# A change to a kernel

A Trainium2 kernel in raw Bass for eight cores. Each change is traced through the code before it is run; then its result is given, and at the end why.

## The inputs

From the reference program:

~~~python
D_MODEL = 2048
BATCH = 2
SEQ = 4096
DEPTH = 1
CHUNK = 64
N_MEM = 256
EPS = 1e-6
NEG = -1e30
MLA_HEADS = 8
MLA_NOPE = 128
MLA_ROPE = 64
MLA_V = 128
MLA_QLORA = 512
MLA_KVLORA = 256
MLA_WIDTH = MLA_HEADS * MLA_V
ROPE_THETA = 10000.0
QUERY_BLOCK = 128
SWA_HEADS = 8
SWA_KV_HEADS = 2
SWA_HEAD_DIM = 64
SWA_WIDTH = SWA_HEADS * SWA_HEAD_DIM
SWA_KV_WIDTH = SWA_KV_HEADS * SWA_HEAD_DIM
WINDOW = 128
WINDOW_CHUNKS = WINDOW // CHUNK
SWA_BLOCK = 128
MEM_HEADS = 4
MEM_HEAD_DIM = 128
MEM_WIDTH = MEM_HEADS * MEM_HEAD_DIM
MIX_WIDTH = MLA_WIDTH + SWA_WIDTH + MEM_WIDTH
N_BUCKETS = 32
MAX_DISTANCE = 128
IN_SIZES = (
    MLA_QLORA,
    MLA_KVLORA,
    MLA_ROPE,
    MLA_WIDTH,
    SWA_WIDTH,
    SWA_KV_WIDTH,
    SWA_KV_WIDTH,
    SWA_WIDTH,
    MEM_WIDTH,
    MEM_WIDTH,
)
IN_WIDTH = 4160
kernel_name = "hybrid_mla_swa_sink_memory_block"
def setup_inputs(seed: int = 0) -> dict:
    key = jax.random.key(seed)
    ks = jax.random.split(key, 16)
    f32 = jnp.float32
    def nrm(k, shape, scale):
        return jax.random.normal(k, shape, f32) * scale
    def gain(k, shape):
        return 1.0 + 0.05 * jax.random.normal(k, shape, f32)
    return {
        "x": jax.random.normal(ks[0], (BATCH, SEQ, D_MODEL), f32),
        "mem": jax.random.normal(ks[1], (BATCH, N_MEM, D_MODEL), f32),
        "norm_in": gain(ks[2], (DEPTH, D_MODEL)),
        "w_in": nrm(ks[3], (DEPTH, D_MODEL, IN_WIDTH), D_MODEL ** -0.5),
        "norm_q": gain(ks[4], (DEPTH, MLA_QLORA)),
        "norm_kv": gain(ks[5], (DEPTH, MLA_KVLORA)),
        "w_uq": nrm(ks[6], (DEPTH, MLA_QLORA, MLA_HEADS * (MLA_NOPE + MLA_ROPE)), MLA_QLORA ** -0.5),
        "w_ukv": nrm(ks[7], (DEPTH, MLA_KVLORA, MLA_HEADS * (MLA_NOPE + MLA_V)), MLA_KVLORA ** -0.5),
        "attn_sinks": nrm(ks[8], (DEPTH, SWA_HEADS), 0.5),
        "rel_bias": nrm(ks[9], (N_BUCKETS, SWA_HEADS), 0.5),
        "norm_mem": gain(ks[10], (DEPTH, D_MODEL)),
        "w_mem_kv": nrm(ks[11], (DEPTH, D_MODEL, 2 * MEM_WIDTH), D_MODEL ** -0.5),
        "w_out": nrm(ks[12], (DEPTH, MIX_WIDTH, D_MODEL), MIX_WIDTH ** -0.5),
        "norm_final": gain(ks[13], (D_MODEL,)),
    }
~~~

## The kernel

This version passes the check below. Parts that the changes do not touch are left out, as marked.

~~~python
import contextlib
import numpy as np
import concourse.bass as bass
import concourse.mybir as mybir
from concourse.bass_utils import run_bass_kernel_spmd
F32 = mybir.dt.float32
BF16 = mybir.dt.bfloat16
I32 = mybir.dt.int32
AF = mybir.ActivationFunctionType
ALU = mybir.AluOpType
D = 2048
S = 4096
# ... lines 13 to 24 left out
SRC = {"cq": 0, "zA": 4, "zS": 12, "zM": 16, "qs": 20, "qm": 24, "mk": 0, "mv": 4}
FIXED = {"xs0_0": 0, "xs0_1": 8192, "xs0_2": 16384, "xs0_3": 24576, "wkv": 32768, "wpe": 49152, "gv": 51200, "ones": 51360}
OUT = ((-2, 0, 0, 0), (0, 0, 1, 1), (0, 0, 1, 1), (0, 0, 1, 1))
SLOTS = {"w": 5, "z": 3, "ze": 3, "pm": 2, "pms": 2, "pw": 4, "rin": 2, "sq": 2, "vT": 2, "vmT": 2,
         "pmb": 9, "p2": 4, "acc": 1, "accb": 1, "rim": 1, "qu": 2, "xo": 3, "junk": 2, "sv": 2, "xl": 4}
def split4(t0, n):
    out = []
    while n > 0:
        out.append((t0, min(4, n)))
        t0, n = t0 + 4, n - 4
    return out
def tiles_of(role):
    t0, n = ROLES[role]
    s = t0 // 128
    return s, (t0 + n + 127) // 128 - s
def units_of(role):
    s, n = tiles_of(role)
    own = split4(s, n) if n != 9 else [(s, 4), (s + 4, 3), (s + 7, 2)]
    rest = split4(0, s)
    return own, rest[-1:] + rest[:-1]
def on_vector(n):
    return (n + 151) / 960.0 + .06
def on_vector_bf16(n):
    return (n / 2.0 + 100) / 960.0 + .06
def on_scalar(n):
# ... lines 50 to 59 stand in the diff
        self.s, self.n = tiles_of(role)
        self.t0, self.NT = ROLES[role]
        self.own, self.rest = units_of(role)
        self.units = self.own + self.rest
        self.no, self.nu = len(self.own), len(self.units)
        self.T = [k * 128 for _, k in self.units]
        e = self.t0 + self.NT
        self.qo = [max(0, self.t0 - 128 * t) for t, _ in self.own]
        self.TQ = [min(128 * (t + k), e) - max(128 * t, self.t0) for t, k in self.own]
        self.O0 = [sum(self.TQ[:u]) for u in range(self.no)]
        self.KO = [sum(self.T[:u]) for u in range(self.nu + 1)]
        self.off = 1 if self.s else 0
        n = (self.NT + 127) // 128
        self.tiles = list(range(n)) if self.NT % 128 == 0 else list(range(n - 3)) + [n - 1, n - 3, n - 2]
        self.list = {e: [] for e in ENGINES}
        self.busy = {e: [(0.0, PARTED[role])] if e in ("act", "dve") else [] for e in ENGINES}
        self.line = {"sp": BEGIN, "pool": BEGIN}
        self.now = PARTED[role]
        self.seq = 0
        self.bank = {}
        self.before = {}
        self.empty = [(0.0, ())] * 8
        self.held = [False] * 8
        self.coming = []
        self.size, self.span, self.first = {}, {}, {}
        self.landed, self.drawn = {}, {}
        self.end = {}
        self.ahead, self.mem, self.spread, self.nh, self.gates, self.late, self.copy = TUNE[role]
# ... lines 88 to 93 left out
    def slot(self, eng, ready, dur, keep=True):
        l = self.busy[eng]
# ... lines 96 to 105 left out
    def lives(self, on, a, b, eng, op):
        for name in on:
            x, y = self.span.get(name, (a, b))
            self.span[name] = (min(a, x), max(b, y))
            self.first[name, eng] = min(self.first.get((name, eng), (a, self.seq, op)), (a, self.seq, op))
    def put(self, eng, ready, op, dur, on=(), ticks=1):
        s = self.slot(eng, ready, dur)
        self.seq += 1
        self.list[eng].append((s, self.seq, op, ticks))
        self.lives(on, s, s + dur, eng, op)
        self.end[op] = s + dur + LATE
        return s + dur + LATE
    def load(self, eng, ready, op, sem, on=(), n=1, mb=0.0, more=0.0):
        s = self.slot(eng, ready, .06 * n if eng == "sp" else .5 * n)
        self.seq += 1
        self.list[eng].append((s, self.seq, op, 0))
        self.drawn[op] = (sem, n)
        a = max(s + .9, self.line[eng]) if mb else s + .9
        both = max(0.0, self.line["pool" if eng == "sp" else "sp"] - a)
        d = mb * MB_US
        t = a + (2 * d if 2 * d <= both else d + both / 2) + .1 * n + more
        if mb:
            self.line[eng] = t
        self.lives(on, s, t + 1.4, eng, op)
        self.end[op] = t + 1.4
# ... lines 131 to 137 left out
    def take(self, n, job):
# ... lines 139 to 142 left out
        for i in range(b, b + n):
            self.held[i] = True
            self.before.setdefault(job, []).extend(self.empty[i][1])
# ... lines 146 to 151 left out
    def pe(self, job, cost, on=(), ready=0.0):
# ... lines 153 to 157 left out
        self.end[job] = self.now + .2
# ... lines 159 to 169 left out
    def run(self, jobs):
        jobs = list(jobs)
        while jobs:
            self.due()
            pick, best, shut = 0, None, set()
            for i, j in enumerate(jobs[:self.ahead]):
                if j[3] in shut:
                    continue
                shut.add(j[3])
# ... lines 179 to 203 left out
        T = self.T[u] if u < self.no else 512
# ... lines 205 to 212 left out
    def cut(self, u):
        return (self.T[u] // 128 + 1) // 2 * 128
# ... lines 215 to 219 left out
    def squares(self, u, key=0.0):
        qt, T = "qt_%d" % (u % 2), self.T[u]
        t2 = self.end.get(("stat", u - 2), 0.0)
        for i in range(8):
# ... lines 224 to 232 left out
            if i:
                t = max(t, self.end.get(("fold", n // 7, n % 7 + 1), 0.0))
# ... lines 235 to 243 left out
        T = self.T[u]
# ... lines 245 to 252 left out
    def latent_sq(self, u, b, t):
        n = self.buf("s2", [128, 2, 512], BF16)
        t = max(t, self.end.get(("lat", u - 1), 0.0))
# ... lines 256 to 262 left out
    def stat(self, u, T):
        if u != "m" and u > self.no and not (("ku", u - 1) in self.end and ("lt", u - 1) in self.end):
# ... lines 265 to 271 left out
        if u != "m" and u > self.no:
            ready = max(t, self.end.get(("ku", u - 1), 0.0), self.end.get(("vT", u - 1), 0.0))
        t = self.put("act", ready, ("r", u), 2 * on_scalar(T), [rn], 2)
        if u != "m":
            self.put("dve", t - on_scalar(T), ("e", u), on_vector(T), [self.en(u)])
# ... lines 277 to 282 left out
    def banded_kv(self, u, b, b2, t):
# ... lines 284 to 287 left out
        T = self.T[u] if u < self.no else 128
        vt = self.buf(self.ring("vT", u), [128, 512], BF16)
        t1 = self.put("dve", t, ("kT", u), on_vector(T), ["kT", self.rn(u)])
        t2 = self.put("dve", t, ("vT", u), on_vector(T), [vt, self.rn(u)])
# ... lines 292 to 294 left out
    def turn_v(self, u):
# ... lines 296 to 299 left out
        t = self.put("dve", t, ("vv", u), on_vector(128 * n), ["vv"])
        self.give(b, 1, t, ("dve", ("vv", u)))
    def lat(self, u, pair):
        T = self.T[u]
# ... lines 304 to 308 left out
        t = self.put("dve", max(t, self.end["e", u], self.end.get(("kvn", u - 1), 0.0)), ("lt", u), on_vector(T), [n, self.en(u)])
# ... lines 310 to 312 left out
        t = self.put("dve", t, ("kvn", u), 2 * on_vector(T), [n, k, "gv"], 2)
        self.give(pair, 2, t, ("dve", ("kvn", u)))
    def kvr(self, u, g):
        job = ("kvr", u, g)
        if g == 0:
            self.take(2, job)
        t = self.pe(job, 16 * columns(self.T[u]), self.xn(u) + ["wkv"], max(self.end["x", u, 1], self.wk_end))
        if g == 1:
            self.latent_sq(u, self.bank["kvr", u, 0][0], t)
    def swr(self, u):
        job = ("swr", u)
        b, b2 = self.take(1, job), self.take(1, job)
        t = self.pe(job, 32 * columns(128), self.xn(u) + ["wkv"])
        self.banded_kv(u, b, b2, t)
    def kpe(self, u):
        job = ("kpe", u)
        b = self.take(1, job)
        c = self.cut(u)
        cs = self.buf("cs_%d" % (u % 2), [128, 2, 256], F32)
        self.load("sp", max(0.0, self.now - 6, self.end.get(("rope", u - 2), 0.0)), ("cs", u), "cs%d" % (u % 2), [cs], 1, .125)
        t = self.pe(job, 16 * columns(c), self.xn(u) + ["wpe" if u < self.no else "wpr"],
                    self.end["wpe",] if u < self.no else self.end["wpr",])
        ku, kw = self.buf("ku_%d" % (u % 2), [128, 256], F32), self.buf("kw_%d" % (u % 2), [128, 256], F32)
        kx, ky = self.buf("kpx%d" % u, [128, c], BF16), self.buf("kpy%d" % u, [128, c], BF16)
        t = max(t, self.end["r", u], self.end.get(("rope", u - 2), 0.0))
        t = self.put("dve", t, ("ku", u), on_vector(c) + on_vector(self.T[u] - c), [ku, self.rn(u)], 2)
# ... lines 339 to 345 stand in the diff
        if self.stat_wait == u + 1 and ("ku", u) in self.end and ("lt", u) in self.end:
            self.at(self.end["ku", u], lambda: self.stat(u + 1, self.T[u + 1]))
    def chunk(self, kind, c):
        if (kind, c) not in self.chunks:
            self.chunks.append((kind, c))
        return self.chunks.index((kind, c))
    def fetch_w(self, key):
        j = self.fetched
        if j < 36:
            n = self.buf(self.ring("w", j), [128, 16, 128], BF16)
            self.load("pool", key, ("w", j), "w%d" % (j % SLOTS["w"]), [n], 1, 1.0)
            self.fetched += 1
    def w_there(self, kind, c):
        j = self.chunks.index((kind, c)) if (kind, c) in self.chunks else len(self.chunks)
        return self.end.get(("w", j), 1e9)
    def gate_there(self, kind, c, u):
        if kind == "zM":
            return self.end.get(("mo", self.mems.index((c, u))), 1e9) - 8
        if kind == "zS":
            return self.end.get(("so", max(x for x in range(self.n) if self.band(x)[0] == u)), 1e9) - 8
        return 0.0
    def proj(self, kind, c, u):
        j = self.chunk(kind, c)
        T = self.TQ[u]
        job = (kind, c, u)
        b = self.take(1, job)
        t = self.pe(job, 16 * columns(T), ["x%d" % u, self.ring("w", j)], self.end["w", j])
        end = self.now
        if kind == "cq":
            f, q = self.buf("cqf_%d" % (u % 2), [128, 4, 512], F32), self.buf("sqq_%d" % (u % 2), [128, 4, 512], BF16)
            t = self.put("dve", max(t, self.end.get(("cqT", u - 2), 0.0)), ("cqf", c, u), on_vector(T), [f])
            self.give(b, 1, t, ("dve", ("cqf", c, u)))
            t = self.put("act", max(t, self.end.get(("cqn", u - 2), 0.0)), ("cqs", c, u), on_scalar(T), [f, q])
            if c == 3:
                self.at(t, lambda: self.cqn(u))
        elif kind in ("qs", "qm"):
            d = self.buf("%s%d" % (kind, u), [128, 4, T], BF16)
            t = self.put("dve", max(t, self.end["r", u]), ("q", kind, c, u), on_vector(T), [d, "r%d" % u])
            self.give(b, 1, t, ("dve", ("q", kind, c, u)))
        else:
# ... lines 386 to 389 left out
            t = self.put("dve", max(t, self.end["r", u], self.end.get(("gate", i - SLOTS["z"]), 0.0)), ("z", i), on_vector(T),
# ... lines 391 to 395 left out
            self.put("dve", t, ("gate", i), k * on_vector(T), [z, ze, g], k)
# ... lines 397 to 400 left out
    def cqn(self, u):
        T = self.TQ[u]
# ... lines 403 to 406 left out
        t = self.put("dve", max(t, self.end["e", u]), ("ql", u), on_vector(T), [n, self.en(u)])
        self.give(b, 1, t, ("dve", ("ql", u)))
        t = self.put("act", t, ("qr", u), 2 * on_scalar(T), [n], 2)
        self.put("dve", t, ("cqT", u), 4 * on_vector(T), [n, d, "cqf_%d" % (u % 2), "gv"], 4)
    def mem_in(self):
# ... lines 412 to 414 left out
        for q in range(4):
# ... lines 416 to 419 left out
            t1 = self.put("act", max(t, self.end.get(("foldm", q - 1), 0.0)), ("sqm", q), on_scalar(1024), [s, d])
# ... lines 421 to 425 left out
    def mem_kv(self, kind, c):
# ... lines 427 to 433 left out
        if kind == "mk":
            t = self.put("dve", t, ("kmT", c), on_vector(256), [self.buf("kmT", [128, 4, 256], BF16), "rm"])
            self.give(b, 1, t, ("dve", ("kmT", c)))
        else:
            v = self.buf(self.ring("vmT", c), [128, 256], BF16)
            t = self.put("dve", t, ("vmT", c), on_vector(256), [v, "rm"])
            self.give(b, 1, t, ("dve", ("vmT", c)))
            self.at(t, lambda: self.turn_m(c))
    def turn_m(self, c):
# ... lines 443 to 445 left out
        t = self.put("dve", t, ("vm", c), on_vector(256), [self.buf("vm", [128, 2, 512], BF16)])
        self.give(b, 1, t, ("dve", ("vm", c)))
    def mem_a(self, i):
        hd, u = self.mems[i]
        T = self.TQ[u]
# ... lines 451 to 454 left out
        t = max(t, self.end.get(("memB", i - SLOTS["pm"]), 0.0))
# ... lines 456 to 461 left out
        T = self.TQ[u]
# ... lines 463 to 466 left out
    def over(self, job, root, out, l, o, t, T, g):
# ... lines 468 to 475 left out
        t = self.put("dve", t, out, on_vector(T), [r, g])
# ... lines 477 to 487 left out
    def swa_a(self, qb, i):
# ... lines 489 to 497 left out
        t = self.put("dve", max(t, self.end["bm",]), ("sw", qb, i), on_vector(8 * w), ["bm"])
        if j >= SLOTS["pw"]:
            t = max(t, self.end.get(("swaB", self.sw_user[j - SLOTS["pw"]]), 0.0))
# ... lines 501 to 508 left out
        on = [self.ring("pw", self.sws[qb, i]) for i in range(len(ks))]
# ... lines 510 to 512 left out
    def small(self, key):
# ... lines 514 to 521 left out
        self.put("dve", t, ("snk",), 5 * on_vector(512), ["sk", "hf", "hi", "hm", "snk"], 5)
    def scale_w(self):
        t = self.end["kv", self.no - 1, 3]
        self.buf("wpr", [128, 16, 64], BF16)
        self.put("dve", t - 8, ("wpr",), on_vector(1024), ["wpe", "wpr", "gv"])
        self.wk_on, self.wk_end = {}, 0.0
        for kc in range(16):
            eng = min(("dve", "act"), key=lambda x: self.slot(x, t, .8, False))
            self.wk_on[eng] = kc
            self.wk_end = max(self.wk_end, self.put(eng, t, ("wk", kc), .8, ["wkv", "gv"]))
    def phase1(self):
# ... lines 533 to 567 left out
        for u in range(no):
# ... lines 569 to 572 left out
            self.run([P("cq", c, u) for c in range(4)] + [(1.7, lambda: self.kpe(u), lambda: self.end.get(("r", u), 1e9) - 2, "own")])
# ... lines 574 to 586 left out
        swa = [(1.5, lambda qb=qb, i=i: self.swa_a(qb, i), lambda qb=qb: self.end.get(("swaB", qb - 2), 1e9 if qb > 1 else 0.0), "swa")
               for qb in range(self.n) for i in range(len(self.band(qb)[4]))]
        mkv = [(1.8, lambda k=k, c=c: self.mem_kv(k, c), lambda: self.end.get(("r", "m"), 1e9) - 1.5, "own")
               for k in ("mk", "mv") for c in range(4)]
        att = [(1.0, lambda i=i: self.mem_a(i), lambda i=i: self.end.get(("memB", i - 2), 1e9 if i > 1 else 0.0), "mem")
               for i in range(len(self.mems))]
        M = self.weave(swa, z("qm", 0, 4))
# ... lines 594 to 604 left out
    def rest_unit(self, u):
        c = 16 * columns(self.T[u])
        there = lambda: max(self.end.get(("x", u, 1), 1e9), self.wk_end)
# ... lines 608 to 618 left out
        l.append((c / 2, end, lambda: self.end.get(("r", u), 1e9) - 2, "rest"))
# ... lines 620 to 632 left out
    def up_jobs(self, p):
# ... lines 634 to 637 left out
        q = lambda: self.end.get(("wuq",), 1e9)
        k = lambda: self.end.get(("wukv",), 1e9)
# ... lines 640 to 646 left out
    def out_of(self, job, b, t, n, name):
        ends = {"act": self.slot("act", t, on_scalar(n), False) + on_scalar(n), "dve": self.slot("dve", t, on_vector(n), False) + on_vector(n)}
        ends["act"] += self.copy
        eng = min(ends, key=lambda x: ends[x])
        self.copier[job] = eng
        t = self.put(eng, t, job, on_scalar(n) if eng == "act" else on_vector(n), [name])
        self.give(b, 2, t, (eng, job))
# ... lines 654 to 658 left out
    def up_qp(self, p, u):
        T = self.TQ[u]
# ... lines 661 to 673 left out
        t = self.put("dve", max(t, self.end["csq",]), ("qp", p, u), 3 * on_vector(T), [a, v, "csq", "Qp%d" % p], 3)
# ... lines 675 to 756 left out
    def front(self, i):
# ... lines 758 to 761 left out
        on = ["K%d" % p, "Qn%d" % p, "Qp%d" % p]
        for u, *_ in st["ps"]:
            on += ["kpx%d" % u, "kpy%d" % u]
# ... lines 765 to 787 left out
    def plus(self, key, kind, out, a, b, w, c0, o):
        self.sums.append((kind, out, a, b, w, c0, o))
        self.p2_left.append(self.p2_end.get(out))
# ... lines 791 to 796 left out
        if out[0] == "accb" and out[1] >= SLOTS["accb"]:
            key = max(key, self.end.get(("sum",) + self.acc_at[out[1] - SLOTS["accb"]], 0.0))
        fast = kind in ("two", "pair")
        self.put("dve", key, ("plus", j), (on_vector_bf16 if fast else on_vector)(2 * w),
# ... lines 801 to 914 left out
    def close(self, p, b):
# ... lines 916 to 924 left out
        t = self.put("dve", t, ("rg", p, b), on_vector(2 * W), [r, "gA%d" % p])
        self.finish(p, b, t)
    def finish(self, p, b, t):
# ... lines 928 to 931 left out
        t = self.put("dve", t, ("yA", p, b), on_vector(2 * self.TQ[b]), ["gA%d" % p, self.ring("rim", self.accs[p, b])])
# ... lines 933 to 947 left out
    def phase3(self):
# ... lines 949 to 951 left out
        for i, k in enumerate(self.tiles):
# ... lines 953 to 959 left out
            for c in range(2 if half else 4):
# ... lines 961 to 969 left out
                t = self.put("dve", max(t, self.end["xo", i]), ("res", i, c), on_vector(512), [x])
                self.give(b, 1, t, ("dve", ("res", i, c)))
                t = self.put("act", t, ("sqo", i, c), on_scalar(512), [x, jk, sv])
                if last:
                    self.put("dve", t, ("pre", i, c), on_vector(512), [x, "gfin"])
# ... lines 975 to 985 left out
                    self.buf("xl_%d" % j, [128, 512], F32)
                e = self.put("dve", max(t, self.end["gfin",]), ("fin", i, j), .5 if last else 1.25,
                             [x, sv, "gfin"] + (["xl_%d" % j] if last else []))
                e = self.load("sp", e, ("st", i, j), "st%d_%d" % (i % SLOTS["xo"], j), [x] + (["xl_%d" % j] if last else []), 1, 1.0 / m)
            self.load_xo(i + SLOTS["xo"], e)
        self.stop = self.now + 20
    def number(self):
        for eng in ENGINES:
            self.list[eng].sort(key=lambda x: x[:2])
        self.tick = {e: {} for e in ENGINES}
        self.order, self.ticked, self.count = {}, {}, {}
        for eng in ENGINES:
            at, self.order[eng], self.ticked[eng] = 0, [], []
            for key, _, op, ticks in self.list[eng]:
                self.order[eng].append(op)
                if op in self.drawn:
                    sem, n = self.drawn[op]
                    self.count[sem] = self.count.get(sem, 0) + 16 * n
                    self.landed[op] = (sem, self.count[sem])
                else:
                    at += ticks
                    self.tick[eng][op] = at
                    self.ticked[eng].append((key, at))
        self.place()
    def passed(self, eng, t):
        return max([at for key, at in self.ticked[eng] if key < t], default=0)
# ... lines 1012 to 1019 stand in the diff
            nbytes[n] = (int(np.prod(shape[1:])) * (2 if dt == BF16 else 4) + 31) // 32 * 32
        span = self.span
        mine = [n for n in names if n not in FIXED]
        here = {n: FIXED[n] for n in FIXED if n in nbytes}
        near = {n: [m for m in names if not (span[m][1] + APART <= span[n][0] or span[n][1] + APART <= span[m][0])] for n in mine}
        rnd = np.random.RandomState(3)
        best = None
        for trial in range(400):
            c = (1, 5, 20, 60, 200)[trial % 5] * 2.0
            f = 0.0 if trial < 5 else .4
            g = {n: nbytes[n] ** (1 + trial // 5 % 2) * (span[n][1] - span[n][0] + c) * rnd.uniform(1 - f, 1 + f) for n in mine}
            at = dict(here)
            for n in sorted(mine, key=lambda n: -g[n]):
                a = 0
                for lo, hi in sorted((at[m], at[m] + nbytes[m]) for m in near[n] if m in at):
                    if lo - a >= nbytes[n]:
                        break
                    a = max(a, hi)
                at[n] = a
            top = max(at[n] + nbytes[n] for n in at)
            before = {n: [m for m in names if at[m] < at[n] + nbytes[n] and at[n] < at[m] + nbytes[m] and span[m][1] <= span[n][0]]
                      for n in mine} if best is None or top <= SBUF1 - SBUF0 else {}
            tight = sum(max(0.0, 8.0 - span[n][0] + max(span[m][1] for m in before[n])) for n in before if before[n])
            key = (max(top, SBUF1 - SBUF0), tight)
            if best is None or key < best[0]:
                best = (key, at, before, top)
        _, self.at, before, self.top = best
        self.claims = {}
        for n in before:
            for eng in ("act", "dve", "pool", "sp"):
# ... lines 1050 to 1058 stand in the diff
    def wait_ge(self, name, value):
        if self.seen.get(name, 0) < value:
            self.e.wait_ge(self.sems[name], value)
            self.seen[name] = value
class Place:
    def __init__(self, nc, DB, R, tag, fixed, dr):
        self.DB, self.dr = DB, dr
        self.t = dict(fixed)
        for n in R.at:
            if n not in self.t:
                shape, dt = R.size[n]
                self.t[n] = nc.alloc_sbuf_tensor_at("%s_%s" % (n, tag), shape, dt, offset=SBUF0 + R.at[n])
                if n in FIXED:
                    fixed[n] = self.t[n]
        gv = self.t["gv"]
        self.g_in, self.g_mem, self.g_q, self.g_kv = gv[:, 0:16], gv[:, 16:32], gv[:, 32:36], gv[:, 36:38]
    def ps(self, b, c0, c1, p0=0, p1=128):
        o = (b % 2) * 512
        return self.DB[b // 2][p0:p1, o + c0:o + c1]
    def two(self, b, T):
        return self.DB[b // 2][:, :].rearrange("p (a b) -> p a b", b=512)[:, :, 0:T]
def xa(R, M, u, kc):
# ... lines 1081 to 1090 stand in the diff
    ones, wkv = M.t["ones"], M.t["wkv"]
    def mm(out, l, r, s0, s1):
        return e.matmul(out, lhsT=l, rhs=r, start=s0, stop=s1, skip_group_check=True)
    for op in R.order["pe"]:
        k = op[0]
        for x, y in R.before.get(op, ()):
            w.wait_ge(x, tick[x][y])
        bs = R.bank.get(op)
        if k == "kv":
            _, u, q = op
            bs = R.bank["kv", u, 0]
            bs = [bs[0], bs[0] + 1, bs[1], bs[2]]
            if u == 0:
                w.wait_ge(*landed["wkv", q])
            w.wait_ge("dve", tick["dve"]["gain", u, 4 * q + 3])
            for g in range(4):
                for kc in range(4 * q, 4 * q + 4):
                    i = mm(M.ps(bs[g], 0, R.T[u]), wkv[:, kc, g * 128:g * 128 + 128], xa(R, M, u, kc), kc == 0, kc == 15)
            i.then_inc(S["pe"], 1)
        elif k == "stat":
            u = op[1]
            if u == "m":
                qt, T = M.t["qtm"], 256
                w.wait_ge("dve", tick["dve"]["foldm", 3])
            else:
# ... lines 1116 to 1154 left out
        elif k == "kpe":
            u = op[1]
            c, T = R.cut(u), R.T[u]
# ... lines 1158 to 1169 left out
        elif k in ("cq", "qs", "qm", "zA", "zS", "zM"):
# ... lines 1171 to 1185 left out
        elif k in ("mk", "mv"):
# ... lines 1187 to 1274 left out
            T = R.T[u]
            w.wait_ge(*landed["wukv",])
            w.wait_ge("dve", tick["dve"]["kvn", u])
            for h in range(2):
                for kc in range(2):
                    c = p * 512 + h * 128
                    i = mm(M.ps(bs[0] + h, 0, T), M.t["wukv"][:, kc, c:c + 128], M.t["kvn%d" % u][:, kc, :], kc == 0, kc == 1)
            i.then_inc(S["pe"], 1)
        elif k == "v":
            _, p, u = op
            w.wait_ge(*landed["wukv",])
            w.wait_ge("dve", tick["dve"]["kvn", u])
            for t in range(R.T[u] // 128):
                for kc in range(2):
                    c = (t % 2) * 256
                    i = mm(M.ps(bs[0] + t // 2, c, c + 256), M.t["kvn%d" % u][:, kc, t * 128:t * 128 + 128],
                           M.t["wukv"][:, kc, p * 512 + 256:p * 512 + 512], kc == 0, kc == 1)
            i.then_inc(S["pe"], 1)
        elif k == "front":
            st = R.steps[op[1]]
            p, b = st["p"], st["b"]
            Q, P, K = M.t["Qn%d" % p], M.t["Qp%d" % p], M.t["K%d" % p]
            x = R.copier["qn", p, b]
            w.wait_ge(x, tick[x]["qn", p, b])
            w.wait_ge("dve", tick["dve"]["qp", p, b])
# ... lines 1300 to 1306 stand in the diff
                q0 = R.O0[b] + c0
                for h in range(2):
                    nope.append((h, o, c, K[:, h, tile * 128:tile * 128 + 128], Q[:, h, q0:q0 + c]))
                lc, part = tile * 128 - R.KO[u], 0
                if lc >= R.cut(u):
                    lc, part = lc - R.cut(u), 1
                for h in range(2):
                    kp = M.t[("kpx%d" if h == part else "kpy%d") % u]
                    rot.append((h, o, c, kp[64 * h:64 * h + 64, lc:lc + 128], P[64 * h:64 * h + 64, q0:q0 + c]))
            seq = rot + nope if op[1] % 2 else nope + rot
            n = len(seq)
            on = set()
            for j, (h, o, c, l, r) in enumerate(seq):
                i = mm(M.ps(bs[0] + h, o, o + c), l, r, h not in on, j >= n - 2)
                on.add(h)
            i.then_inc(S["pe"], 1)
        elif k == "back":
            n = op[1]
            st = R.steps[n]
            p, b = st["p"], st["b"]
            ob = R.ob[p, b]
            if st["first"]:
                for u in range(R.nu):
                    if u <= b or u >= R.no:
                        x = R.copier["v", p, u]
# ... lines 1332 to 1369 left out
def scalar(e, S, R, M):
    w = Waits(e, S)
    tick, landed = R.tick, R.landed
# ... lines 1373 to 1378 left out
    for op in R.order["act"]:
# ... lines 1380 to 1400 left out
        elif k == "r":
# ... lines 1402 to 1405 left out
            if u != "m" and u > R.no:
                w.wait_ge("dve", tick["dve"]["ku", u - 1])
# ... lines 1408 to 1466 left out
        elif k in ("mr", "sr"):
# ... lines 1468 to 1494 left out
        elif k in ("qn", "k", "v"):
# ... lines 1496 to 1554 left out
def vector(e, S, R, M):
    w = Waits(e, S)
    tick, landed = R.tick, R.landed
    mult, add = ALU.mult, ALU.add
    def tt(o, a, b, f):
        return e.tensor_tensor(out=o, in0=a, in1=b, op=f)
    for op in R.order["dve"]:
        k = op[0]
        claim(R, w, "dve", op)
        if k == "gain":
# ... lines 1565 to 1567 left out
            e.tensor_scalar(out=M.t["x%d" % u][:, kc, :], in0=M.t["xs%d_%d" % (u, kc // 4)][:, kc % 4, :],
                            scalar1=M.g_in[:, kc:kc + 1], scalar2=None, op0=mult).then_inc(S["dve"], 1)
        elif k == "fold":
# ... lines 1571 to 1576 left out
            tt(qt[:, :, 0:T], qt[:, :, 0:T], sq[:, :, 0:T], add).then_inc(S["dve"], 1)
        elif k == "e":
# ... lines 1579 to 1583 left out
            e.tensor_scalar(out=M.t[R.en(u)][:, 0:T], in0=M.ps(R.bank["stat", u][0], 0, T), scalar1=EPS / D,
                            scalar2=EPS * EPS, op0=mult, op1=add).then_inc(S["dve"], 1)
        elif k in ("kT", "vT"):
# ... lines 1587 to 1597 left out
            if k == "kT":
                at = 128 * R.key_tile(u)
                tt(M.t["kT"][:, at:at + T], M.ps(b, 0, T), r, mult).then_inc(S["dve"], 1)
            else:
                if u >= 2:
                    w.wait_ge("pe", tick["pe"]["turn", u - 2])
                tt(M.t[R.ring("vT", u)][:, 0:T], M.ps(b, 0, T), r, mult).then_inc(S["dve"], 1)
# ... lines 1605 to 1607 left out
            w.wait_ge("pe", tick["pe"]["turn", u])
            e.tensor_copy(out=M.t["vv"][:, at:at + n, :], in_=M.ps(R.bank["turn", u][0], 0, 128 * n)
                          .rearrange("p (a b) -> p a b", b=128)).then_inc(S["dve"], 1)
        elif k == "lt":
            u = op[1]
            T = R.T[u]
            w.wait_ge("pe", tick["pe"]["lat", u])
            w.wait_ge("dve", tick["dve"]["e", u])
            if u:
                w.wait_ge("dve", tick["dve"]["kvn", u - 1])
            e.scalar_tensor_tensor(out=M.t["lt"][:, 0:T], in0=M.ps(R.bank["lat", u][0], 0, T), scalar=1.0 / 256,
                                   in1=M.t[R.en(u)][:, 0:T], op0=mult, op1=add).then_inc(S["dve"], 1)
        elif k == "kvn":
            u = op[1]
            T = R.T[u]
            b = R.bank["kv", u, 0][0] if u < R.no else R.bank["kvr", u, 0][0]
            w.wait_ge("act", tick["act"]["lr", u])
            for i in range(2):
                e.scalar_tensor_tensor(out=M.t["kvn%d" % u][:, i, :], in0=M.ps(b + i, 0, T), scalar=M.g_kv[:, i:i + 1],
                                       in1=M.t["lt"][:, 0:T], op0=mult, op1=mult).then_inc(S["dve"], 1)
        elif k == "ku":
            u = op[1]
            c, T = R.cut(u), R.T[u]
            b = R.bank["kpe", u][0]
            ku, r = M.t["ku_%d" % (u % 2)], M.t[R.rn(u)]
# ... lines 1633 to 1643 stand in the diff
            w.wait_ge("pe", tick["pe"]["cq", c, u])
            if u >= 2:
                w.wait_ge("dve", tick["dve"]["cqT", u - 2])
            e.tensor_copy(out=M.t["cqf_%d" % (u % 2)][:, c, 0:T], in_=M.ps(R.bank["cq", c, u][0], 0, T)).then_inc(S["dve"], 1)
        elif k == "ql":
            u = op[1]
            T, q = R.TQ[u], R.qo[u]
            w.wait_ge("pe", tick["pe"]["cqn", u])
            w.wait_ge("dve", tick["dve"]["e", u])
            if u >= 2:
                w.wait_ge("dve", tick["dve"]["cqT", u - 2])
            e.scalar_tensor_tensor(out=M.t["ql_%d" % (u % 2)][:, 0:T], in0=M.ps(R.bank["cqn", u][0], 0, T), scalar=1.0 / 512,
                                   in1=M.t[R.en(u)][:, q:q + T], op0=mult, op1=add).then_inc(S["dve"], 1)
        elif k == "cqT":
            u = op[1]
            T = R.TQ[u]
            w.wait_ge("act", tick["act"]["qr", u])
            w.wait_ge("dve", tick["dve"]["cqf", 3, u])
            for c in range(4):
                e.scalar_tensor_tensor(out=M.t["cqT%d" % u][:, c, :], in0=M.t["cqf_%d" % (u % 2)][:, c, 0:T],
                                       scalar=M.g_q[:, c:c + 1], in1=M.t["ql_%d" % (u % 2)][:, 0:T], op0=mult,
                                       op1=mult).then_inc(S["dve"], 1)
        elif k == "q":
            _, kind, c, u = op
            T, q = R.TQ[u], R.qo[u]
            w.wait_ge("pe", tick["pe"][kind, c, u])
            w.wait_ge("act", tick["act"]["r", u])
            tt(M.t["%s%d" % (kind, u)][:, c, :], M.ps(R.bank[kind, c, u][0], 0, T), M.t["r%d" % u][:, q:q + T],
               mult).then_inc(S["dve"], 1)
        elif k == "z":
# ... lines 1674 to 1681 left out
            tt(M.t[R.ring("z", n)][:, 0:T], M.ps(R.bank[job][0], 0, T), M.t["r%d" % u][:, q:q + T], mult).then_inc(S["dve"], 1)
        elif k == "gate":
# ... lines 1684 to 1688 left out
            if kind == "zA":
                tt(M.t["gA%d" % (c // 2)][:, c % 2, o:o + T], z, ze, mult).then_inc(S["dve"], 1)
            else:
                g = M.t["g" + kind[1]][:, c, o:o + T]
                tt(z, z, ze, mult).then_inc(S["dve"], 1)
# ... lines 1694 to 1698 left out
                tt(g, z, g, mult).then_inc(S["dve"], 1)
        elif k == "gm":
# ... lines 1701 to 1704 left out
            e.tensor_scalar(out=M.t["xm"][:, kc, :], in0=M.t["xms"][:, i, :], scalar1=M.g_mem[:, kc:kc + 1], scalar2=None,
                            op0=mult).then_inc(S["dve"], 1)
        elif k == "foldm":
# ... lines 1708 to 1712 left out
            tt(qt[:, :, :], qt[:, :, :], M.t["sqm"][:, :, :], add).then_inc(S["dve"], 1)
            if q == 3:
                w.wait_ge("dve", tick["dve"][op] - 1)
                tt(qt[:, 0:2, :], qt[:, 0:2, :], qt[:, 2:4, :], add).then_inc(S["dve"], 1)
        elif k == "kmT":
# ... lines 1718 to 1720 left out
            tt(M.t["kmT"][:, c, :], M.ps(R.bank["mk", c][0], 0, 256), M.t["rm"][:, :], mult).then_inc(S["dve"], 1)
        elif k == "vmT":
# ... lines 1723 to 1727 left out
            tt(M.t[R.ring("vmT", c)][:, :], M.ps(R.bank["mv", c][0], 0, 256), M.t["rm"][:, :], mult).then_inc(S["dve"], 1)
# ... lines 1729 to 1733 left out
        elif k == "pms":
# ... lines 1735 to 1740 left out
            tt(M.t[R.ring("pms", n)][:, 0:T], pm[:, 0, 0:T], pm[:, 1, 0:T], add).then_inc(S["dve"], 1)
        elif k == "mo":
# ... lines 1743 to 1746 left out
            tt(M.t["gM"][:, hd, o:o + T], M.ps(R.bank["memB", n][1], 0, T), M.t[R.ring("rin", R.rins["memB", n])][:, 0:T],
               mult).then_inc(S["dve"], 1)
        elif k == "sw":
# ... lines 1750 to 1758 left out
            e.scalar_tensor_tensor(out=io, in0=io, scalar=0.125, in1=bias, op0=mult, op1=add).then_inc(S["dve"], 1)
        elif k == "so":
# ... lines 1761 to 1766 left out
            tt(M.t["gS"][:, :, at:at + c], o, r, mult).then_inc(S["dve"], 1)
        elif k == "snk":
# ... lines 1769 to 1775 left out
            tt(hf, hf, hm, mult).then_inc(S["dve"], 1)
            w.wait_ge("dve", n - 2)
            tt(sk, sk, hf, ALU.subtract).then_inc(S["dve"], 1)
            w.wait_ge("dve", n - 1)
            e.tensor_copy(out=M.t["snk"][:, :], in_=sk).then_inc(S["dve"], 1)
        elif k == "wk":
# ... lines 1782 to 1784 left out
            e.tensor_scalar(out=M.t["wkv"][:, kc, :], in0=M.t["wkv"][:, kc, :], scalar1=M.g_in[:, kc:kc + 1], scalar2=None,
                            op0=mult).then_inc(S["dve"], 1)
        elif k == "wpr":
            w.wait_ge(*landed["gv",])
            w.wait_ge(*landed["wpe",])
            tt(M.t["wpr"][:, :, :], M.t["wpe"][:, :, :], M.g_in.unsqueeze(2).to_broadcast([128, 16, 64]),
               mult).then_inc(S["dve"], 1)
        elif k in ("qn", "k", "v"):
# ... lines 1793 to 1795 left out
        elif k == "qp":
            _, p, u = op
            T, o, j = R.TQ[u], R.O0[u], R.qps[p, u]
            a, v, cs = M.t["qu_%d" % (j % 2)][:, 0:T], M.t["qv_%d" % (j % 2)][:, 0:T], M.t["csq"]
            w.wait_ge(*landed["csq",])
            w.wait_ge(*landed["qv", p, u])
            tt(a, a, cs[:, 0, o:o + T], mult).then_inc(S["dve"], 1)
            tt(v, v, cs[:, 1, o:o + T], mult).then_inc(S["dve"], 1)
            w.wait_ge("dve", tick["dve"][op] - 1)
            tt(M.t["Qp%d" % p][:, o:o + T], a, v, add).then_inc(S["dve"], 1)
# ... lines 1806 to 1811 left out
        elif k == "plus":
# ... lines 1813 to 1828 left out
            else:
                tt(view(out, c0), view(a, c0), view(b, o), add).then_inc(S["dve"], 1)
        elif k == "rg":
# ... lines 1832 to 1837 left out
            tt(r, r, M.t["gA%d" % p][:, :, o:o + T], mult).then_inc(S["dve"], 1)
        elif k == "yA":
# ... lines 1840 to 1844 left out
            tt(M.t["gA%d" % p][:, :, o:o + T], M.two(R.ob[p, b], T), M.t[R.ring("rim", R.accs[p, b])][:, :, 0:T],
               mult).then_inc(S["dve"], 1)
        elif k == "res":
# ... lines 1848 to 1851 left out
            tt(x, M.ps(R.bank["out", i, c][0], 0, 512), x, add).then_inc(S["dve"], 1)
        elif k == "pre":
# ... lines 1854 to 1857 left out
            tt(x, x, M.t["gfin"][:, c * 512:c * 512 + 512], mult).then_inc(S["dve"], 1)
        elif k in ("tot", "half"):
# ... lines 1860 to 1862 left out
            e.tensor_reduce(out=sv[:, 4:5], in_=sv[:, 0:m], op=add, axis=mybir.AxisListType.X).then_inc(S["dve"], 1)
        elif k == "both":
# ... lines 1865 to 1867 left out
            tt(sv[:, 4:5], sv[:, 4:5], M.t["sv2"][:, 0:1], add).then_inc(S["dve"], 1)
        elif k == "fin":
# ... lines 1870 to 1873 left out
            if R.half_tile(R.tiles[i]):
                p = slice(64 * j, 64 * j + 64)
                e.scalar_tensor_tensor(out=x[p, 0:1024], in0=x[p, 0:1024], scalar=sv[p, 6:7], in1=gf[p, 1024 * j:1024 * j + 1024],
                                       op0=mult, op1=mult).then_inc(S["dve"], 1)
            elif i == len(R.tiles) - 1:
                w.wait_ge("dve", tick["dve"]["pre", i, j])
                e.tensor_scalar(out=M.t["xl_%d" % j][:, :], in0=x[:, 512 * j:512 * j + 512], scalar1=sv[:, 6:7], scalar2=None,
                                op0=mult).then_inc(S["dve"], 1)
            else:
                c = slice(1024 * j, 1024 * j + 1024)
                e.scalar_tensor_tensor(out=x[:, c], in0=x[:, c], scalar=sv[:, 6:7], in1=gf[:, c], op0=mult,
                                       op1=mult).then_inc(S["dve"], 1)
        else:
            assert False, op
def gpsimd(e, S, R, M, ops):
    w = Waits(e, S)
    tick, landed, dr = R.tick, R.landed, M.dr
    for op in ops:
# ... lines 1892 to 1903 left out
                        ).then_inc(S["wkv%d" % q], 16)
        elif k == "wpe":
            e.dma_start(out=M.t["wpe"][:, :, :].rearrange("p a b -> p (a b)"),
                        in_=dr["wkv"][1048576:1048576 + 131072].rearrange("(p c) -> p c", c=1024)).then_inc(S["wpe"], 16)
        elif k == "ones":
            e.memset(M.t["ones"][:, :], 1.0).then_inc(S["pool"], 1)
        elif k == "idb":
            e.dma_start(out=M.t["idb"][:, :], in_=dr["idn"][:, :]).then_inc(S["idb"], 16)
        elif k == "w":
            j = op[1]
            kind, c = R.chunks[j]
            src = dr["wmk"][c + SRC[kind]] if kind in ("mk", "mv") else dr["wti"][SRC[kind] + c]
            if j >= SLOTS["w"]:
                w.wait_ge("pe", tick["pe"][R.chunk_end[j - SLOTS["w"]]])
            e.dma_start(out=M.t[R.ring("w", j)][:, :, :].rearrange("p a b -> p (a b)"),
                        in_=src).then_inc(S["w%d" % (j % SLOTS["w"])], 16)
        elif k == "x":
            _, u, h = op
            T = R.T[u]
            o = 2048 * R.KO[u] + h * 1024 * T
            n = 2 * (u - R.no) + h - R.nh
            if n >= 0:
                v = R.no + n // 2
                w.wait_ge("pe", tick["pe"]["kpe", v])
                w.wait_ge("act", tick["act"]["sq", v, 4 * (n % 2) + 3])
# ... lines 1929 to 1953 stand in the diff
            e.dma_start(out=M.t["wukv"][:, :, :].rearrange("p a b -> p (a b)"), in_=dr["wukv"][:, :]).then_inc(S["wukv"], 16)
        elif k == "wuq":
            e.dma_start(out=M.t["wuq"][:, :, :].rearrange("p a b -> p (a b)"), in_=dr["wuq"][:, :]).then_inc(S["wuq"], 16)
        elif k == "wo":
            i = op[1]
            e.dma_start(out=M.t["wo%d" % i][:, :, :].rearrange("p a b -> p (a b)"), in_=dr["wo"][i]).then_inc(S["wo%d" % i], 16)
        else:
            assert False, op
def sync(e, S, R, M, ops):
    w = Waits(e, S)
    tick, landed, dr = R.tick, R.landed, M.dr
    for op in ops:
        k = op[0]
        claim(R, w, "sp", op)
        if k == "gv":
            e.dma_start(out=M.t["gv"][:, :], in_=dr["gv"][:, :]).then_inc(S["gv"], 16)
        elif k == "cs":
# ... lines 1971 to 1977 stand in the diff
            u = op[1]
            ku, kw = M.t["ku_%d" % (u % 2)], M.t["kw_%d" % (u % 2)]
            w.wait_ge("dve", tick["dve"]["ku", u])
            for g in range(4):
                c = R.cut(u) if g < 2 else R.T[u] - R.cut(u)
                i0 = 32 * (g ^ 1)
                e.dma_start(out=kw[32 * g:32 * g + 32, 0:c], in_=ku[i0:i0 + 32, 0:c]).then_inc(S["kw%d" % (u % 2)], 16)
# ... lines 1985 to 1991 stand in the diff
                            ).then_inc(S["ky%d" % (u % 2)], 16)
        elif k == "xm":
            q = op[1]
            if q:
                w.wait_ge("dve", tick["dve"]["gm", q - 1, 3])
                w.wait_ge("act", tick["act"]["sqm", q - 1])
            e.dma_start(out=M.t["xms"][:, :, :].rearrange("p a b -> p (a b)"),
                        in_=dr["xm"][:, q * 1024:q * 1024 + 1024]).then_inc(S["xm"], 16)
        elif k == "bm":
            e.dma_start(out=M.t["bm"][:, :, :].rearrange("p a b -> p (a b)"), in_=dr["swab"][:, :]).then_inc(S["bm"], 16)
        elif k == "sks":
            e.dma_start(out=M.t["sk"][:, :], in_=dr["sinkr"][:, :]).then_inc(S["sk"], 16)
            e.dma_start(out=M.t["hm"][:, :], in_=dr["hm"][:, :]).then_inc(S["sk"], 16)
        elif k == "csq":
            e.dma_start(out=M.t["csq"][:, :, :].rearrange("p a b -> p (a b)"),
                        in_=dr["csq"][0:256 * R.NT].rearrange("(p c) -> p c", c=2 * R.NT)).then_inc(S["csq"], 16)
        elif k == "qv":
            _, p, u = op
            T, j = R.TQ[u], R.qps[p, u]
            a, v = M.t["qu_%d" % (j % 2)], M.t["qv_%d" % (j % 2)]
            w.wait_ge("act", tick["act"]["qu", p, u])
            for g in range(4):
                i0 = 32 * (g ^ 1)
                e.dma_start(out=v[32 * g:32 * g + 32, 0:T], in_=a[i0:i0 + 32, 0:T]).then_inc(S["qv%d" % (j % 2)], 16)
        elif k == "xo":
# ... lines 2017 to 2074 left out
    for r, R in enumerate(plans):
# ... lines 2076 to 2184 left out
    for core in range(8):
# ... lines 2186 to 2231 left out
    for core in range(8):
# ... lines 2233 to 2235 left out
~~~

## The check

Each version is built for the chip and then run in the instruction-level simulator with its race detector on. The run must end, and the outputs must be finite and agree with the reference within bounds. A version can fail by a data race, a semaphore race, a deadlock, NaN or inf, wrong values, a read of memory that it has not written, or a refusal by the build. The simulator fills memory that was never written with NaN and refuses most reads of bytes that still belong to an earlier tile.

## Change 1, to the kernel above

~~~diff
--- before.py
+++ after.py
@@ -50,10 +50,9 @@
     return .25 + n / 1200.0
 def columns(*ns):
     return sum(n / 2400.0 + 0.0025 for n in ns)
-POOLS = ("ku", "kw", "cs")
 APART = 1.5
 BEGIN, PARTED, LATE, MB_US, SWAP = 9.0, (12.0, 19.0, 24.0, 26.0), .2, 2.95, 6.0
-TUNE = ((10, 6, 1.2, 3, 7, 6, 1.0), (8, 0, 1.2, 3, 8, 6, 1.0), (10, 0, 2.6, 4, 5, 6, 1.0), (8, 2, 2.6, 4, 6, 6, 0.6))
+TUNE = ((10, 6, 1.2, 3, 7, 6, 1.0), (8, 0, 1.2, 3, 8, 6, 1.0), (10, 0, 2.6, 4, 5, 6, 1.0), (8, 2, 2.6, 4, 5, 6, 0.6))
 class Plan:
     def __init__(self, role):
         self.role = role
@@ -339,7 +338,7 @@
         self.give(b, 1, t, ("dve", ("ku", u)))
         t = self.load("sp", t, ("kw", u), "kw%d" % (u % 2), [ku, kw], 4, 0.0, SWAP)
         k = 1 if self.T[u] == 2 * c else 2
-        t = self.put("pool", max(t, self.end["cs", u]), ("rope", u), k * 2.3, [ku, kw, cs, kx, ky], 3 * k)
+        t = self.put("dve", max(t, self.end["cs", u]), ("rope", u), 3 * k * on_vector(c), [ku, kw, cs, kx, ky], 3 * k)
         self.load("sp", t, ("ky", u), "ky%d" % (u % 2), [kx, ky], 2, 0.0, SWAP)
         self.stat_next(u)
     def stat_next(self, u):
@@ -1012,8 +1011,8 @@
     def place(self):
         names = [n for n in self.size if n in self.span]
         for n in names:
-            if n[:2] in POOLS:
-                self.span[n] = (self.span[n][0], self.span[n][1] + 20.0)
+            if n[:3] == "xo_":
+                self.span[n] = (self.span[n][0], self.stop)
         nbytes = {}
         for n in names:
             shape, dt = self.size[n]
@@ -1050,9 +1049,7 @@
                 if before[n] and (n, eng) in self.first:
                     op = self.first[n, eng][2]
                     t = max(span[m][1] for m in before[n])
-                    p = max([span[m][1] - 20.0 for m in before[n] if m[:2] in POOLS], default=0.0)
-                    x = self.claims.get((eng, op), (0.0, 0.0))
-                    self.claims[eng, op] = (max(x[0], t), max(x[1], p))
+                    self.claims[eng, op] = max(t, self.claims.get((eng, op), 0.0))
 class Waits:
     def __init__(self, e, sems):
         self.e, self.sems, self.seen = e, sems, {}
@@ -1081,10 +1078,9 @@
     n, T = R.xn(u), R.T[u]
     return M.t[n[0]][:, kc, 0:T] if u < R.no else M.t[n[kc // 8]][:, kc % 8 * T:kc % 8 * T + T]
 def claim(R, w, eng, op):
-    t, p = R.claims.get((eng, op), (0.0, 0.0))
+    t = R.claims.get((eng, op), 0.0)
     for x in ("pe", "act", "dve"):
         w.wait_ge(x, R.passed(x, t))
-    w.wait_ge("pool", R.passed("pool", p))
 def tensor(e, S, R, M):
     w = Waits(e, S)
     tick, landed = R.tick, R.landed
@@ -1300,7 +1296,7 @@
             for u, *_ in st["ps"]:
                 x = R.copier["k", p, u]
                 w.wait_ge(x, tick[x]["k", p, u])
-                w.wait_ge("pool", tick["pool"]["rope", u])
+                w.wait_ge("dve", tick["dve"]["rope", u])
                 w.wait_ge(*landed["ky", u])
             nope, rot = [], []
             for u, tile, o, c0, c, _ in st["ps"]:
@@ -1633,11 +1629,30 @@
             w.wait_ge("pe", tick["pe"]["kpe", u])
             w.wait_ge("act", tick["act"]["r", u])
             if u >= 2:
-                w.wait_ge("pool", tick["pool"]["rope", u - 2])
+                w.wait_ge("dve", tick["dve"]["rope", u - 2])
             for h, t0, t1 in ((0, 0, c), (1, c, T)):
                 n = t1 - t0
                 tt(ku[64 * h:64 * h + 64, 0:n], M.ps(b, 0, n, 64 * h, 64 * h + 64), r[64 * h:64 * h + 64, t0:t1],
                    mult).then_inc(S["dve"], 1)
+        elif k == "rope":
+            u = op[1]
+            c = R.cut(u)
+            ku, kw, cs = M.t["ku_%d" % (u % 2)], M.t["kw_%d" % (u % 2)], M.t["cs_%d" % (u % 2)]
+            n = R.T[u] - c
+            w.wait_ge("dve", tick["dve"]["ku", u])
+            w.wait_ge(*landed["cs", u])
+            w.wait_ge(*landed["kw", u])
+            for p, m in (((0, 128), c),) if n == c else (((0, 64), c), ((64, 128), n)):
+                p = slice(*p)
+                if n != c and p.start:
+                    t = tick["dve"][op] - 3
+                else:
+                    t = tick["dve"][op] - (3 if n == c else 6)
+                tt(ku[p, 0:m], ku[p, 0:m], cs[p, 0, 0:m], mult).then_inc(S["dve"], 1)
+                tt(kw[p, 0:m], kw[p, 0:m], cs[p, 1, 0:m], mult).then_inc(S["dve"], 1)
+                w.wait_ge("dve", t + 2)
+                tt(M.t["kpx%d" % u][p, 0:m], ku[p, 0:m], kw[p, 0:m],
+                                add).then_inc(S["dve"], 1)
         elif k == "cqf":
             _, c, u = op
             T = R.TQ[u]
@@ -1929,25 +1944,6 @@
             e.dma_start(out=M.t[R.xn(u)[h]][:, 0:8 * T].rearrange("p (q c) -> p q c", c=4 * T),
                         in_=dr["xu"][o:o + 1024 * T].rearrange("(q p c) -> p q c", p=128, c=4 * T)
                         ).then_inc(S[R.xn(u)[h]], 16)
-        elif k == "rope":
-            u = op[1]
-            c = R.cut(u)
-            ku, kw, cs = M.t["ku_%d" % (u % 2)], M.t["kw_%d" % (u % 2)], M.t["cs_%d" % (u % 2)]
-            n = R.T[u] - c
-            w.wait_ge("dve", tick["dve"]["ku", u])
-            w.wait_ge(*landed["cs", u])
-            w.wait_ge(*landed["kw", u])
-            for p, m in (((0, 128), c),) if n == c else (((0, 64), c), ((64, 128), n)):
-                p = slice(*p)
-                if n != c and p.start:
-                    t = tick["pool"][op] - 3
-                else:
-                    t = tick["pool"][op] - (3 if n == c else 6)
-                e.tensor_tensor(out=ku[p, 0:m], in0=ku[p, 0:m], in1=cs[p, 0, 0:m], op=ALU.mult).then_inc(S["pool"], 1)
-                e.tensor_tensor(out=kw[p, 0:m], in0=kw[p, 0:m], in1=cs[p, 1, 0:m], op=ALU.mult).then_inc(S["pool"], 1)
-                w.wait_ge("pool", t + 2)
-                e.tensor_tensor(out=M.t["kpx%d" % u][p, 0:m], in0=ku[p, 0:m], in1=kw[p, 0:m],
-                                op=ALU.add).then_inc(S["pool"], 1)
         elif k == "sel":
             e.dma_start(out=M.t["sel"][:, :], in_=dr["sel"][:, :]).then_inc(S["sel"], 16)
         elif k == "wukv":
@@ -1971,7 +1967,7 @@
             u = op[1]
             c = R.cut(u)
             if u >= 2:
-                w.wait_ge("pool", tick["pool"]["rope", u - 2])
+                w.wait_ge("dve", tick["dve"]["rope", u - 2])
             e.dma_start(out=M.t["cs_%d" % (u % 2)][:, :, 0:c], in_=dr["csk"][u * 65536:u * 65536 + 256 * c]
                         .rearrange("(p a c) -> p a c", a=2, c=c)).then_inc(S["cs%d" % (u % 2)], 16)
         elif k == "kw":
@@ -1985,7 +1981,7 @@
         elif k == "ky":
             u = op[1]
             kx, ky = M.t["kpx%d" % u], M.t["kpy%d" % u]
-            w.wait_ge("pool", tick["pool"]["rope", u])
+            w.wait_ge("dve", tick["dve"]["rope", u])
             for h in range(2):
                 c = R.T[u] - R.cut(u) if h else R.cut(u)
                 e.dma_start(out=ky[64 - 64 * h:128 - 64 * h, 0:c], in_=kx[64 * h:64 * h + 64, 0:c]
~~~

### Trace

1. The diff in order.
 - `POOLS` goes, and one number of role 3's `TUNE` row goes 6 to 5. By the unpacking `self.ahead, self.mem, self.spread, self.nh, self.gates, ...` it is `gates`.
 - `kpe`: `rope` is put on "dve" instead of "pool", still 3k ticks, duration `3 * k * on_vector(c)`.
 - `place`: the 20 us stretch of names beginning ku, kw, cs goes; `xo_` spans now end at `self.stop`.
 - `claims`: pairs become one time; `claim` loses its wait on semaphore `pool`.
 - PE `front`, DVE `ku`, SP `cs` and SP `ky`: wait on dve's `rope` tick instead of pool's.
 - The `rope` body moves from `gpsimd` to `vector`, touching ku_, kw_, cs_, kpx.

2. Ticks. Case n == c (T=512, cut=256): k=1, three ticks. The body emits mult, mult, add, each `then_inc(S["dve"], 1)`: three. Case T=384: `cut` is (3+1)//2*128 = 256, n=128, k=2, six ticks, and the loop runs twice: six. T=128: cut=128, n=0, so k=2 and the second pass has m=0, with an empty access. Could a zero-width operand now occur? The same slices `ku[p, 0:m]` were formed before on another engine, and `ku` already issues `tt(ku[64*h..., 0:n], ...)` with n=0 on Vector in that case, as `ky` and `kw` would for DMA. So either such a unit has no existence in the plans or zero width is tolerated on Vector. The unit sizes depend on `ROLES`, which is left out; the existing Vector `ku` keeps this from being new.

3. Inner waits. For n == c with final tick F: t = F-3, and the add waits dve >= F-1, which is both mults. For n != c, first half: t = F-6, waits F-4, the count after two mults. Second half: t = F-3, waits F-1. Each is reached by instructions ahead of the waiter on the same queue, so no self-block. The Trainium skill's Vector engine page says that program order does not make a same-engine read-after-write safe and a semaphore does; here the semaphore stands between the mults and the add. The two mults write different tensors.

4. Inputs of `rope`. ku: `w.wait_ge("dve", tick["dve"]["ku", u])`. cs: `landed["cs", u]`. kw: `landed["kw", u]`, four DMAs, 64 more counts. Waiting for kw also means that the DMAs reading ku finished before ku is overwritten in place. Closed for read-before-write and write-during-read.

5. Reuse by parity, u=0, 1, 2. ku(2) writes ku_0: waits dve `rope` 0, whose tick covers its last add and with it both readers. kw(2)'s DMA waits ku(2), and so transitively rope 0. cs(2)'s DMA waits rope 0 directly. Last trips obey the same formula. The numbers for semaphores kw0 and cs0: the second trip's increments start only after rope 0 passed its waits on the first trip's, so no mixing.

6. ky's semaphore is shared by u and u-2 and read by PE. Could ky(2) add while ky(0) is in flight? `ky` waits rope 2, on either engine. The chain ku(2) after rope(0) with SP issuing ky(0) and then kw(2) gives issue order. The move renames the awaited semaphore and preserves these edges exactly: rope(2) followed ku(2) and kw(2) before, and does now. It remains a small residual risk, not created here; whether the detector orders DMAs of one queue is not printed.

7. Readers of kpx and kpy. `front` waits dve `rope` u and `landed["ky", u]`; `ky` reads kpx after dve `rope`. Every printed pool wait on rope was renamed: front, ku, cs, ky. The tick lookup `tick["pool"]["rope", u]` no longer exists, and no printed line still uses it. Left-out lines are unchanged code, not guessed at.

8. Deadlock. Does the in-order Vector queue now stop at rope for a DMA which needs something later on Vector? rope's ready time is max(kw load end, cs end); kw's is after ku(u)'s end; cs's is at least the end of rope u-2. `put` starts an op no earlier than its ready time and `number` sorts by start. So ku(u) precedes rope(u) on Vector, and SP has kw before ky in time. Every dependency points to an earlier planned start, including cs, whose `self.end.get(("rope", u-2))` now carries the Vector time. The wait graph follows planned time, so it has no cycle from this. Rope stalls Vector if SP is late, which costs time only.

9. Pool's queue loses rope. Which orders did later Pool DMAs draw from it? `x` waits for PE `kpe` v and ACT `sq` explicitly; `w` waits for PE `chunk_end`; the rest call on claims. The remaining printed Pool increment is the `ones` memset. ku, kw, cs and kpx tenants are now last touched by Vector or PE, both inside the claim loop.

10. Claims without the stretch. A new tenant at ku's bytes waits `passed(x, t)` with t the end of ku's span, which includes rope's start+dur. `ticked` holds rope's start key, below t, so its last tick is counted. Before, Pool's inexact timing needed the stretch and `pool` part; with Vector, order and tick are exact even if the estimate errs. DMA accesses to these buffers finish before rope, by step 4; kpx's DMA read by ky is awaited by `front`. Could PE's `kpe` bank be concerned? Its giver is still `("dve", ("ku", u))`.

11. A claim could wait on its own future: t is at most span start, and the claiming op starts no earlier, while `passed` takes keys strictly below t. No cycle.

12. `xo_` spans. Stores read xo last, except on the last tile, and claims have no DMA wait, so a later tenant on xo bytes would race; lengthening to `self.stop` (last PE time + 20) forbids such a tenant. Could it shorten a span? Only if a last store ended over 20 us after the last matmul; the epilogue is a few Vector and Scalar ops and the stores, and a tenant would have to start after that. `self.stop` is set at the end of `phase3`; `number` calls `place`. The call order is left out, but `number` needs all lists complete.

13. Space. The stretch's removal frees time for ku, kw, cs and csq; the xo stretch adds overlap only among the last buffers. The total cannot be formed from printed lines, nor is the check on `top` printed.

14. Operands. `tt` takes fp32 SBUF inputs starting at partition 0 or 64; each pair starts in the same quadrant, so the cross-quadrant hang that the Trainium skill describes for Vector does not arise. The output kpx is bf16 in SBUF, with no PSUM narrow write. `ku`'s PSUM read is unchanged. `mult` and `add` are defined in `vector`.

15. The `gates` change: role 3 only, its use is unseen; it shifts schedule choices, and the code's waits come from ticks that follow the schedule.

16. Weighing: all waits, ticks and reuse edges follow the move consistently. The riskiest new access is rope's in-place overwrite of ku on Vector while kw's DMAs read it, closed by `w.wait_ge(*landed["kw", u])`. The remaining doubts are the replanned layout and unseen lines. The forecast is a pass.

Verdict before the run: it passes the check (chance of passing: 80 in 100).

### Result

The version passed the check. It also gave the right result on a Trainium2 chip.

## Why change 1 passed

A near version failed with a data race:

~~~text
RaceCondition: Single-core race (core 0)
WRITE(xl_0_r3_707) without proper synchronization with prior op READ(xo_0_r3_583) that updates s_st0_1 to 32, but this WRITE only waited on s_st0_1 >= 16. The prior op is SDMA packets on HWDGE queue of SP (qSPDynamicHW) engines 0,1,2,3,4,5,6,7,8,9,10,11,12,13,14,15 (#118 on engine 0).
Prior Instruction I-1558 :  SP DMACopy out=[dt.float32@out_set+787456:[[2048, 128], [1, 1024]]] in=[dt.float32@xo_0_r3_583_set+1024:[[2048, 128], [1, 1024]]] queue=qSPDynamicHW mode=Copy oob_is_err=True cce_op=AluOpType.bypass single_packet=False ant_dge_precooked=True  update:S[s_st0_1]+=16
[cut]
~~~

From that version to this one:

~~~diff
--- before.py
+++ after.py
@@ -1011,4 +1011,7 @@
     def place(self):
         names = [n for n in self.size if n in self.span]
+        for n in names:
+            if n[:3] == "xo_":
+                self.span[n] = (self.span[n][0], self.stop)
         nbytes = {}
         for n in names:
~~~

The easiest break is SBUF reuse after the replan. `place` lets two names share bytes when their planned spans lie `APART` apart, and `claim` then waits only for `("pe", "act", "dve")`, never for a DMA. That suffices for `ku_`, `kw_` and `cs_`: their last user is now the Vector `rope`, which itself waits on `landed["kw", u]` and `landed["cs", u]`. It does not suffice for `xo_0`, whose last access is the store `("st", i, j)`, known to the plan only as an estimated end.

The near version differs only by the missing loop `if n[:3] == "xo_": self.span[n] = (self.span[n][0], self.stop)`. There `xl_0` was laid over bytes of `xo_0`. The message shows the SP DMACopy that reads `xo_0_r3_583` and takes `s_st0_1` to 32, while the write of `xl_0_r3_707` had waited only for 16, an earlier store's count. The writer is likely `fin`, whose printed line writes `xl_%d`.

With the span run to `self.stop`, an `xl_` buffer that starts before then is in `near` of every `xo_` buffer and cannot share its bytes. The deciding rule comes from the code (claims cover no DMA); the message confirms it. The skill page on DMA agrees that completion is known only from the full semaphore count.

The trace in hindsight. The forecast was right. Step 12 decided it: "claims have no DMA wait, so a later tenant on xo bytes would race" is the near version's failure, and its closing line is the hunk that differs. Step 16 ranked another access, rope's overwrite of `ku`, as riskiest; its closing line holds, but the near run broke at `xo_`. Recounted: 3 and 6 ticks, waits F-1, F-4 and F-1, 64 counts for `kw`; all stand. The result settles, for the simulator, the space doubt of step 13, the unseen `gates` of step 15 and the `ky` semaphore sharing of step 6. Steps 7, 8, 12 and 15 rested partly on left-out lines (other waits, `slot`, the epilogue, the use of `gates`); step 10's reason for the old stretch was a guess.

To carry over. When a change replans buffer lifetimes in a planner whose reuse waits cover only engine counts, check each buffer whose last reader is a DMA: let its span bar later tenants, or have the new writer wait for that DMA's full semaphore count.
